# A change to a kernel

A Trainium2 kernel in raw Bass. Each change is traced through the code before it is run; then its result is given, and at the end why.

## The inputs

From the reference program:

~~~python
D_MODEL = 1024
BATCH = 1
SEQ = 512
DEPTH = 2
GLA_HEADS = 4
GLA_DK = 64
GLA_DV = 128
GLA_GATE_RANK = 16
GLA_GATE_TEMP = 16.0
GLA_CHUNK = 64
NSA_HEADS = 8
NSA_KV_GROUPS = 2
NSA_HPG = NSA_HEADS // NSA_KV_GROUPS
NSA_DH = 64
NSA_CMP_BLOCK = 32
NSA_CMP_STRIDE = 16
NSA_CMP_HIDDEN = 128
NSA_SEL_BLOCK = 64
NSA_TOPN = 16
NSA_WINDOW = 512
NSA_QBLOCK = 128
NSA_BRANCHES = 3
SGU_WIDTH = 2 * D_MODEL
SGU_GROUPS = 8
SGU_CHUNK = 128
FFN_HIDDEN = 4 * D_MODEL
NORM_EPS = 1e-6
NEG_BIG = -1e30
POS_BIG = 1e30
EVEN_PROJ_SIZES = (GLA_HEADS * GLA_DK, GLA_HEADS * GLA_DK, GLA_HEADS * GLA_DV, GLA_GATE_RANK, GLA_HEADS * GLA_DV, NSA_HEADS * NSA_DH, NSA_KV_GROUPS * NSA_DH, NSA_KV_GROUPS * NSA_DH, NSA_KV_GROUPS * NSA_DH, NSA_KV_GROUPS * NSA_DH, NSA_KV_GROUPS * NSA_DH, NSA_KV_GROUPS * NSA_DH, NSA_HEADS * NSA_BRANCHES)
EVEN_PROJ_WIDTH = sum(EVEN_PROJ_SIZES)
EVEN_MIX_WIDTH = GLA_HEADS * GLA_DV + NSA_HEADS * NSA_DH
DEPTH_2 = 1
HEAD_DIM = 64
N_HEADS_B = 4
def setup_inputs(seed=0):
    out = dict(first_inputs(seed))
    for name, value in second_inputs(seed + 1).items():
        if name != "x":
            out[name + "_2"] = value
    return out
def setup_inputs(seed=0):
    import zlib
    import numpy as np
    out = dict(_drawn_inputs(seed))
    spreads = {}
    factors = {'nsa_gate_b': 4.701,
     'o_ln_g': 3.8,
     'o_ln_b': 8.0,
     'b_ada_2': 6.216,
     'norm_mix_2': 8.0,
     'norm_ffn_2': 8.0,
     'norm_final_2': 2.781}
    for name, (base, spread) in spreads.items():
        noise = np.random.default_rng([zlib.crc32(name.encode()), seed]).standard_normal(out[name].shape)
        drawn = base * np.exp(spread * noise) if base else spread * noise
        out[name] = jnp.asarray(drawn.astype(out[name].dtype))
    for name, factor in factors.items():
        out[name] = (out[name] * factor).astype(out[name].dtype)
    return out
~~~

## The kernel

This version passes the check below. Parts that the changes do not touch are left out, as marked.

~~~python
from contextlib import ExitStack
import numpy as np
import concourse.bass as bass
from concourse import mybir
F32 = mybir.dt.float32
F32R = mybir.dt.float32r
I32 = mybir.dt.int32
ALU = mybir.AluOpType
ACT = mybir.ActivationFunctionType
AX = mybir.AxisListType
P = 128
SEQ, D = 512, 1024
NT = SEQ // P
# ... lines 14 to 17 left out
HD = 64
GQ, GK, GV, GLR, GR, NQ, KC = 0, 256, 512, 1024, 1040, 1552, 2064
KS, VS, KW, VW, NG = 2320, 2448, 2576, 2704, 2832
GLA_HEADS, CH = 4, 64
# ... lines 22 to 33 left out
        self.engine, self.semaphore, self.n = engine, semaphore, 0
# ... lines 35 to 64 left out
def program(nc, A, out):
    S, N_TILES, N_UNITS = plan()
# ... lines 67 to 81 left out
    with ctx:
# ... lines 83 to 127 left out
        W_, M_, R_, E_, X_, Y_ = 0, 4, 20, 24, 34, 66
# ... lines 129 to 138 left out
        e_t = place("e_t", [P, 8, SEQ], Y_)
# ... lines 140 to 142 left out
        o_gla = place("o_gla", [P, 4, SEQ], Y_ + 36)
        g_v = place("g_v", [P, NT, 512], Y_ + 44)
        v_sw = place("v_sw", [P, NT, 4, HD], Y_ + 52)
# ... lines 146 to 154 left out
        v_cmp = place("v_cmp", [P, NT, 2, HD], W_)
# ... lines 156 to 159 left out
        am = place("am", [P, 2, 2, P], E_ + 8)
        cum = place("cum", [P, 2, SEQ], M_)
        t1 = place("t1", [P, 2, SEQ], M_ + 4)
        state = place("state", [P, 2, 8, P], M_ + 8)
        gn_square = place("gn_square", [P, 4, SEQ], M_ + 8)
# ... lines 165 to 168 left out
        cmp_w2 = place("cmp_w2", [P, 2, HD], R_ + 1.5)
# ... lines 170 to 215 left out
        ps = ctx.enter_context(nc.psum_tensor("ps", [P, 8, 512], F32))
# ... lines 217 to 231 left out
        act_chain, dve_chain, pool_chain = sem("act_chain"), sem("dve_chain"), sem("pool_chain")
# ... lines 233 to 238 left out
        gla_a, gla_am, gla_ket, gla_ds, gla_s, gla_o, gla_oe = (sem(x) for x in (
            "gla_a", "gla_am", "gla_ket", "gla_ds", "gla_s", "gla_o", "gla_oe"))
        gn_sq, gn_mm, gn_ms, gn_rs, gn_spread, gn_done = (sem(x) for x in (
            "gn_sq", "gn_mm", "gn_ms", "gn_rs", "gn_spread", "gn_done"))
# ... lines 243 to 298 left out
        def e_unit(x):
            return {1: (1, 0), 2: (0, 1)}.get(x, divmod(x, 2))
# ... lines 301 to 354 left out
        def _(sp):
# ... lines 356 to 447 left out
            ends = [(t, slice(0, D)) for t in range(3)] + [(3, slice(0, D // 2)), (3, slice(D // 2, D))]
# ... lines 449 to 453 left out
        def _(pool):
# ... lines 455 to 475 left out
            chain.link(nc.gpsimd.affine_select(out=gla_mask[:, CH:P], in_=gla_mask[:, CH:P], compare_op=ALU.is_ge,
                                               fill=0.0, base=-CH, pattern=[[0, CH]], channel_multiplier=1))
            nc.gpsimd.memset(am[:, :, :, :], 0.0)
# ... lines 479 to 488 left out
            nc.gpsimd.memset(keep[:, 0:SEQ:CH], 0.0).then_inc(e_masks, 1)
            pool.wait_ge(cmp_mm, 1)
            nc.gpsimd.memset(v_cmp[:, :, :, :], 0.0).then_inc(e_masks, 1)
            for hd in range(GLA_HEADS):
                pool.wait_ge(bank_free, 4 + DENSE_E + hd + 1)
                pool.wait_ge(gn_done, hd + 1)
                nc.gpsimd.tensor_tensor(o_gla[:, hd, :], o_gla[:, hd, :], e_t[:, 4 + hd, :], ALU.mult).then_inc(gla_value, 1)
# ... lines 496 to 541 left out
        def _(act):
            chain = Chain(act, act_chain)
            def split_hi(n, slot, arrived, used):
# ... lines 545 to 547 left out
                nc.scalar.activation(w_hi[:, slot, :], w_raw[:, slot, :], ACT.Copy).then_inc(w_hi_ready, 1)
# ... lines 549 to 572 left out
            def square_m(t, e, src, dst):
                c = e % 16
                return nc.scalar.activation(dst, src, ACT.Square, scale=1.0 / 32.0, accum_out=ss[:, c:c + 1])
# ... lines 576 to 583 left out
            def first_hi():
                for k in range(DK):
                    act.wait_ge(xt_done, k + 1)
                    nc.scalar.activation(x_hi[:, k, :], ps[:, k, :], ACT.Copy, scale=col_gain[:, 0, k:k + 1]).then_inc(x_hi_ready, 1)
            def turned_hi(p, a):
                for k in range(DK):
# ... lines 590 to 596 left out
                    elif p >= 4:
                        value = work[:, k // 2 % 2, 0:256]
                        chain.link(nc.scalar.activation(value, src, ACT.Identity, scale=gain, bias=col_bias[:, p - 4, k:k + 1]))
                        nc.scalar.activation(dst, value, ACT.Copy).then_inc(x_hi_ready, 1)
                    else:
                        nc.scalar.activation(dst, src, ACT.Copy, scale=gain).then_inc(x_hi_ready, 1)
# ... lines 603 to 606 left out
            def post(pass_no, e, partial, h_before, p):
# ... lines 608 to 620 left out
                def head_split_hi(i):
                    act.wait_ge(w_loaded[(n + i) % 2], loaded(n + i))
                    nc.scalar.activation(head_hi[p, i][:, :], w_raw[:, (n + i) % 2, :], ACT.Copy).then_inc(w_hi_ready, 1)
# ... lines 624 to 641 left out
            def copy_sum(pass_no):
                for t in range(NT):
                    act.wait_ge(mm_done, sum_done(pass_no, t))
                    nc.scalar.activation(m[:, t, :], bank_pair(t), ACT.Copy).then_inc(acc_free, 1)
# ... lines 646 to 661 left out
            nc.scalar.activation(small[:, 0:1], h[:, 0, 0:1], ACT.Copy).then_inc(bank_free, 4)
# ... lines 663 to 669 left out
            cload(w_gate[HD:HD + RANK, :], A["gla_w_gate"][0], e_loaded)
# ... lines 671 to 674 left out
            def take_in(x):
# ... lines 676 to 679 left out
                if name == "small" and f == 0:
                    o = nc.scalar.activation(f_row[HD:P, :], src[HD:P, :], ACT.Copy)
                elif name == "small":
                    turned_gates = src[:, 0:NT * 32].rearrange("p (t c) -> p t c", t=NT)
                    o = nc.scalar.activation(branch_gate[:, :, :], turned_gates[:, :, 32 - NG_COLS:32], ACT.Copy)
                elif name == "gq":
                    o = nc.scalar.activation(e_t[:, f, :], src, ACT.Copy, scale=HD ** -0.5)
                elif name == "gk":
                    o = nc.scalar.activation(e_t[:, 2 + f, :], src, ACT.Copy)
                elif name in ("gv0", "gv1"):
                    c = 256 * (name == "gv1")
                    o = nc.scalar.activation(g_v[:, 2 * f:2 * f + 2, c:c + 256], src.rearrange("p (t c) -> p t c", t=2), ACT.Copy)
                elif name == "kc":
                    for g in range(2):
                        lo = ps[g * HD:(g + 1) * HD, bank_, :]
                        nc.scalar.activation(x_c[0:HD, 2 * f + g, :], lo, ACT.Copy)
                        o = nc.scalar.activation(x_c[HD:P, 2 * f + g, 0:SEQ - 1], lo[:, 1:SEQ], ACT.Copy)
                elif name in ("nq0", "nq1"):
                    for z in range(2):
                        r = slice(z * HD, (z + 1) * HD)
                        nc.scalar.activation(nq_s[r, 4 * (name == "nq1") + 2 * f + z, :], ps[r, bank_, :], ACT.Copy,
                                             scale=HD ** -0.5).then_inc(heads_hi, 1)
                    return
                elif name == "ks_kw":
                    if f == 0:
                        act.wait_ge(gla_mm, 2)
                    for g in range(2):
                        r, other = slice(g * HD, (g + 1) * HD), slice((1 - g) * HD, (2 - g) * HD)
                        nc.scalar.activation(key_hi[f][g][r, :], ps[r, bank_, :], ACT.Copy).then_inc(heads_hi, 1)
                        nc.scalar.activation(key_hi[f][g][other, :], ps[r, bank_, :], ACT.Copy).then_inc(heads_hi, 1)
                    return
                else:
                    if f == 0:
                        act.wait_ge(bank_free, 4 + 18)
                    o = nc.scalar.activation(v_sw[:, 2 * f:2 * f + 2, :, :], src.rearrange("p (t x d) -> p t x d", t=2, x=4),
                                             ACT.Copy)
                o.then_inc(bank_free, 1)
            def gate_logs():
                for b_ in range(2):
                    act.wait_ge(gla_mm, b_ + 1)
                    chain.link(nc.scalar.activation(cum[:, b_, :], ps[:, 6 + b_, :], ACT.Identity, bias=b_gate[:, b_:b_ + 1]))
                    chain.link(nc.scalar.activation(t1[:, b_, :], cum[:, b_, :], ACT.Abs))
                    chain.link(nc.scalar.activation(t1[:, b_, :], t1[:, b_, :], ACT.Exp, scale=-1.0))
                for b_ in range(2):
                    nc.scalar.activation(t1[:, b_, :], t1[:, b_, :], ACT.Ln, bias=1.0).then_inc(gla_pre, 1)
            def decays():
                for b_ in range(2):
                    act.wait_ge(gla_log, b_ + 1)
                    nc.scalar.activation(chunk_decay[:, b_, :], cum[:, b_, CH - 1:SEQ:CH], ACT.Exp)
                    chain.link(nc.scalar.activation(t1[:, b_, :], cum[:, b_, :], ACT.Exp))
                    nc.scalar.activation(cum[:, b_, :], cum[:, b_, :], ACT.Exp, scale=-1.0)
                    nc.scalar.activation(k_end[:, b_, :], k_end[:, b_, :], ACT.Exp).then_inc(gla_exp, 1)
            def keep_k_end(v):
                act.wait_ge(gla_am, v + 1)
                nc.scalar.activation(k_end_t[:, v % 2, :], ps[:, 3, P:2 * P], ACT.Copy).then_inc(gla_ket, 1)
            def keep_o(v):
                b_, t = divmod(v, 4)
                act.wait_ge(gla_o, v + 1)
                if v == 0:
                    act.wait_ge(cmp_x_ready, 2)
# ... lines 740 to 746 stand in the diff
                nc.scalar.activation(part, part, ACT.Exp).then_inc(cmp_exped, 1)
            def cmp_keep(w):
                act.wait_ge(cmp_turned, w + 1)
                nc.scalar.activation(cmp_pt[:, 4 * w:4 * w + 4, :], ps[:, 7, :].rearrange("p (h q) -> p h q", h=4),
                                     ACT.Copy).then_inc(cmp_kept, 1)
            def cmp_copy(w):
# ... lines 753 to 763 stand in the diff
            def in_between(x):
                if x == 1:
                    gate_logs()
                if x == 4:
                    decays()
                if x == 5:
                    act.wait_ge(gates_added, 1)
                    nc.scalar.activation(branch_gate[:, :, :], branch_gate[:, :, :], ACT.Sigmoid).then_inc(gates_added, 1)
                    act.wait_ge(e_masks, 1)
                if 7 <= x < 15:
                    keep_k_end(x - 7)
                if x == 12:
                    act.wait_ge(cmp_mm, 1)
                    nc.scalar.activation(cmp_hid[:, :, 0:CMP_N], ps[:, 7, 0:4 * CMP_N].rearrange("p (c n) -> p c n", c=4),
                                         ACT.Gelu_apprx_tanh).then_inc(cmp_act, 1)
                if x == 13:
                    act.wait_ge(e_masks, 2)
                    act.wait_ge(cmp_mm, 2)
                    nc.scalar.activation(k_cmp[:, :, :], ps[:, 7, 128:192].rearrange("p (g c) -> p g c", g=2), ACT.Copy)
                    for t in range(NT):
                        r = slice(32 * t, 32 * t + 32)
                        o = nc.scalar.activation(v_cmp[r, t, :, :], ps[r, 7, 192:320].rearrange("p (g c) -> p g c", g=2), ACT.Copy)
                    o.then_inc(cmp_act, 1)
                if x == 14:
                    cmp_copy(0)
# ... lines 789 to 798 stand in the diff
                if x == 18:
                    cmp_keep(1)
            st = S["e_in"]
            for x in range(DENSE_E):
                if x == 1:
                    split_hi(2, 0, loaded(2), 1)
                elif x % 2 == 0 and x > 2:
                    n = x // 2 + 1
                    split_hi(n, n % 2, loaded(n), x)
                ahead_of(x)
                take_in(x)
                in_between(x)
            def n_stat(u):
                return att_stat[:, u % 2, :]
            def n_exp(u, z):
                it, t, half = N_UNITS_E[u]
                nk = P * (t + 1)
                act.wait_ge(n_maxed, 2 * u + z + 1)
                if u >= 2:
                    act.wait_ge(n_turned, 2 * (u - 2) + z + 1)
                nc.scalar.activation(n_prob[:, u % 2, z, 0:nk], ps[:, 2 * (u % 2) + z, 0:nk], ACT.Exp, scale=-1.0,
                                     bias=n_stat(u)[:, z:z + 1], accum_out=n_stat(u)[:, 2 + z:3 + z]).then_inc(n_exped, 1)
            def n_copy(u, z):
                it, t, half = N_UNITS_E[u]
                nk = P * (t + 1)
                act.wait_ge(n_turned, 2 * u + z + 1)
                if u >= 3:
                    act.wait_ge(n_valued, 2 * ((u - 3) // 2) + z + 1)
                nc.scalar.activation(n_prob_t[u % 3][:, z, 0:nk], ps[:, 4 + 2 * z, 0:nk], ACT.Copy).then_inc(n_copied, 1)
            def take_r(x):
                act.wait_ge(mm_done, x + 1)
                nc.scalar.activation(e_t[:, 4 + x - DENSE_E, :], ps[:, 7, :], ACT.Tanh, scale=0.5).then_inc(r_tanh, 1)
            def gla_high(hd):
                act.wait_ge(gla_value, hd + 1)
                nc.scalar.activation(gla_hi[:, hd, :], o_gla[:, hd, :], ACT.Copy).then_inc(gla_hi_ready, 1)
            def split_hi_part(n, part):
                if part == 0:
                    act.wait_ge(w_loaded[n % 2], loaded(n))
                    act.wait_ge(mm_done, 2 * (n - 1))
                c = slice(part * TILE // 2, (part + 1) * TILE // 2)
                o = nc.scalar.activation(w_hi[:, n % 2, c], w_raw[:, n % 2, c], ACT.Copy)
                if part:
                    o.then_inc(w_hi_ready, 1)
            for u in range(2):
                n_exp(u, 0)
                n_exp(u, 1)
# ... lines 845 to 858 left out
            for hd in range(GLA_HEADS):
# ... lines 860 to 900 left out
            def y_high(f):
                act.wait_ge(y_value, f + 1)
                nc.scalar.activation(y_hi[:, f, :], work[:, f % 2, :], ACT.Copy).then_inc(y_hi_ready, 1)
# ... lines 904 to 908 left out
            for i in range(st.count):
# ... lines 910 to 915 left out
                if i == 2:
                    for half in range(2):
                        act.wait_ge(ws_mm, half + 1)
                        nc.scalar.activation(w_st[:, 4 * half:4 * half + 4, :].rearrange("p g t -> p (g t)"),
                                             ps[:, 4 + half, :], ACT.Copy).then_inc(ws_copied, 1)
                if i == 4:
                    for half in range(2):
                        act.wait_ge(ws_mm, half + 3)
                        nc.scalar.activation(w_sum[:, 4 * half:4 * half + 4, :].rearrange("p g t -> p (g t)"),
                                             ps[:, 6 + half, :], ACT.Copy).then_inc(ws_copied, 1)
# ... lines 926 to 939 left out
            for i in range(6):
                if i > 1:
                    split_next(st, i, 0, i // 2)
                for f in range(2):
# ... lines 944 to 952 left out
                    nc.scalar.activation(dst, src, ACT.Copy, scale=HD ** -0.5 if u < 6 else 1.0).then_inc(bank_free, 1)
            def copy_v(name, i, q, it, first_col):
                st = S[name]
                split_next(st, i, q, it)
                for f in range(2):
                    act.wait_ge(mm_done, st.done + 2 * i + f + 1)
                    nc.scalar.activation(v_ab[:, 2 * f:2 * f + 2, first_col:first_col + 256],
                                         ps[:, (st.unit + 2 * i + f) % 4, :].rearrange("p (t c) -> p t c", t=2),
                                         ACT.Copy).then_inc(bank_free, 1)
            copy_v("s_va", 0, 0, 0, 0)
            def keep_far(x):
# ... lines 964 to 967 left out
                nc.scalar.activation(s_prob[:, x % 2, :].rearrange("p (r j) -> p r j", r=4),
                                     ps[:, (st.unit + 2 + x) % 4, :].rearrange("p (j r) -> p r j", r=4),
                                     ACT.Copy).then_inc(bank_free, 1)
            def take_far(x):
                act.wait_ge(far_turned, x + 1)
                nc.scalar.activation(v_ab[:, :, 256 + P * x:256 + P * (x + 1)],
                                     ps[:, 4 + x, :].rearrange("p (r c) -> p r c", r=4), ACT.Copy).then_inc(far_ready, 1)
# ... lines 975 to 992 left out
            def copy_turned(u):
# ... lines 994 to 999 left out
                nc.scalar.activation(s_prob_t[:, s, 0:n], ps[:, 2 + s, 0:n], ACT.Copy).then_inc(a_copied, 1)
            def take_filled(j):
# ... lines 1002 to 1011 left out
                elif name == "s_qkb":
                    nc.scalar.activation(q_kb[:, 2 * i + f, :], src, ACT.Copy,
                                         scale=HD ** -0.5 if i == 0 else 1.0).then_inc(bank_free, 1)
                elif kind == "straight":
                    nc.scalar.activation(v_ab[:, 2 * f:2 * f + 2, 768:1024], src.rearrange("p (t c) -> p t c", t=2),
                                         ACT.Copy).then_inc(bank_free, 1)
# ... lines 1018 to 1055 left out
            for f in range(DK):
                act.wait_ge(y_value, 16 + f + 1)
                nc.scalar.activation(mg_hi[:, f, :], gate_of(f), ACT.Copy).then_inc(y_hi_ready, 1)
# ... lines 1059 to 1089 left out
            first, second = slice(0, D // 2), slice(D // 2, D)
# ... lines 1091 to 1097 left out
        def _(dve):
# ... lines 1099 to 1207 left out
                normed(t, t)
            first_lo()
            split_counted(1)
            def gate_sums():
                dve.wait_ge(e_masks, 1)
                for b_ in range(2):
                    dve.wait_ge(gla_pre, b_ + 1)
                    chain.link(nc.vector.tensor_scalar(cum[:, b_, :], cum[:, b_, :], 0.0, None, ALU.min))
                    chain.link(nc.vector.tensor_tensor(cum[:, b_, :], cum[:, b_, :], t1[:, b_, :], ALU.subtract))
                    chain.link(nc.vector.tensor_scalar(cum[:, b_, :], cum[:, b_, :], 1.0 / 16.0, None, ALU.mult))
                    chain.link(nc.vector.tensor_tensor_scan(cum[:, b_, :], keep[:, :], cum[:, b_, :], 0.0,
                                                            ALU.mult, ALU.add))
                    c3 = cum[:, b_, :].rearrange("p (n c) -> p n c", c=CH)
                    nc.vector.tensor_tensor(k_end[:, b_, :].rearrange("p (n c) -> p n c", c=CH),
                                            c3[:, :, CH - 1:CH].broadcast_to([P, 8, CH]), c3,
                                            ALU.subtract).then_inc(gla_log, 1)
            def decayed():
                dve.wait_ge(bank_free, 4 + 6)
                for b_ in range(2):
                    dve.wait_ge(gla_exp, b_ + 1)
                    nc.vector.tensor_tensor(e_t[:, b_, :], e_t[:, b_, :], t1[:, b_, :], ALU.mult)
                    chain.link(nc.vector.tensor_tensor(k_end[:, b_, :], k_end[:, b_, :], e_t[:, 2 + b_, :], ALU.mult))
                    nc.vector.tensor_tensor(e_t[:, 2 + b_, :], e_t[:, 2 + b_, :], cum[:, b_, :], ALU.mult).then_inc(gla_ops, 1)
            def cmp_blocks(step):
                x, part = divmod(step, 2)
                if step >= 2:
                    dve.wait_ge(cmp_step, step - 1)
                for g in range(2):
                    src = x_c[:, 2 * x + g, :].rearrange("p (c s) -> p s c", s=CMP_STRIDE)
                    o = nc.vector.tensor_tensor(
                        cmp_x[:, step % 2, :, g, :], src[:, 0:CMP_STRIDE:2, part:part + CMP_N],
                        cmp_pos[:, x, 8 * part:8 * part + 8].unsqueeze(2).broadcast_to([P, 8, CMP_N]), ALU.add)
                o.then_inc(cmp_x_ready, 1)
            def keep_causal(v):
                dve.wait_ge(gla_a, v + 1)
                if v >= 2:
                    dve.wait_ge(gla_o, v - 1)
                for j in range(2):
                    o = nc.vector.copy_predicated(am[:, v % 2, j, :], gla_mask[:, :].bitcast(I32),
                                                  ps[:, 3 + j, 0:P])
                o.then_inc(gla_am, 1)
            def next_states(v):
                b_, t = divmod(v, 4)
                dve.wait_ge(gla_ds, v + 1)
                for c in range(2 if t < 3 else 1):
# ... lines 1253 to 1259 stand in the diff
                part = cmp_p[:, 4 * w:4 * w + 4, :, :]
                dve.wait_ge(cmp_scored, w + 1)
                add = nc.vector.tensor_tensor(
                    part, ps[:, 7, :].rearrange("p (t h c) -> p h t c", h=4, t=NT),
                    cmp_add[:, :, :].unsqueeze(1).broadcast_to([P, 4, NT, 32]), ALU.add)
                chain.link(add)
                flat = part.rearrange("p h t c -> p (h t) c")
                chain.link(nc.vector.tensor_reduce(stat, flat, AX.X, ALU.max))
                nc.vector.tensor_tensor(flat, flat, stat.unsqueeze(2).broadcast_to([P, 16, 32]),
                                        ALU.subtract).then_inc(cmp_less, 1)
            def cmp_scale(w):
                stat = small[:, 32 + 16 * w:48 + 16 * w]
                part = cmp_p[:, 4 * w:4 * w + 4, :, :]
                flat = part.rearrange("p h t c -> p (h t) c")
                dve.wait_ge(cmp_exped, w + 1)
                chain.link(nc.vector.tensor_tensor(part, part, cmp_one[:, :, :].unsqueeze(1).broadcast_to([P, 4, NT, 32]),
                                                   ALU.mult))
                chain.link(nc.vector.tensor_reduce(stat, flat, AX.X, ALU.add))
                chain.link(nc.vector.tensor_scalar(stat, stat, 1e-30, None, ALU.max))
                chain.link(nc.vector.reciprocal(stat, stat))
                dve.wait_ge(gates_added, 2)
                chain.link(nc.vector.tensor_tensor(
                    stat.rearrange("p (h t) -> p h t", h=4), stat.rearrange("p (h t) -> p h t", h=4),
                    branch_gate[:, :, 12 * w:12 * w + 12:3].rearrange("p t h -> p h t"), ALU.mult))
                nc.vector.tensor_tensor(flat, flat, stat.unsqueeze(2).broadcast_to([P, 16, 32]),
                                        ALU.mult).then_inc(cmp_ready, 1)
            def gn_scale(hd):
                dve.wait_ge(gn_spread, hd + 1)
                nc.vector.scalar_tensor_tensor(o_gla[:, hd, :], o_gla[:, hd, :], gla_norm[:, hd:hd + 1], ps[:, 3 + hd, :],
                                               ALU.mult, ALU.mult).then_inc(gn_done, 1)
            def in_between(x):
                if x == 2:
                    gate_sums()
                if x == 3:
                    dve.wait_ge(e_loaded, 16 * 3)
                    dve.wait_ge(bank_free, 4 + 3)
                    nc.vector.tensor_tensor(branch_gate[:, :, :], branch_gate[:, :, :],
                                            gate_rows[:, :].unsqueeze(1).broadcast_to([P, NT, NG_COLS]),
                                            ALU.add).then_inc(gates_added, 1)
                if x == 5:
                    nc.vector.memset(state[:, :, 0, :], 0.0)
                    chain.link(nc.vector.memset(n_causal[:, 0:SEQ - P], 0.0))
                    nc.vector.tensor_copy(n_causal[:, SEQ - P:SEQ], causal[:, :])
                    decayed()
                if 7 <= x < 15:
# ... lines 1305 to 1325 left out
                if x == 19:
                    for hd in range(GLA_HEADS):
                        gn_scale(hd)
            def heads_low(x):
                bank_ = x % 3
                for z in range(2):
                    r, other = slice(z * HD, (z + 1) * HD), slice((1 - z) * HD, (2 - z) * HD)
                    hd = 2 * (x - 12) + z
                    dve.wait_ge(heads_hi, hd + 1)
                    o = nc.vector.scalar_tensor_tensor(nq_s[other, hd, :], ps[r, bank_, :], HD ** -0.5,
                                                       nq_s[r, hd, :].bitcast(F32), ALU.mult, ALU.subtract)
                o.then_inc(bank_free, 1)
            def keys_low(x):
                bank_, f = x % 3, x - 16
                for g in range(2):
                    r, other = slice(g * HD, (g + 1) * HD), slice((1 - g) * HD, (2 - g) * HD)
# ... lines 1342 to 1376 left out
            def n_take(pair):
                it, t, half = N_UNITS_E[2 * pair]
                toks = slice(t * P, (t + 1) * P)
                src, hi, lo = ps[:, 5, 0:P], nsa_hi[:, it, toks], nsa_lo[:, it, toks]
# ... lines 1381 to 1383 left out
            def gate_r(x):
# ... lines 1385 to 1388 left out
                nc.vector.scalar_tensor_tensor(e_t[:, 4 + hd, :], e_t[:, 4 + hd, :], 1.0, ps[:, 7, :],
                                               ALU.add, ALU.mult).then_inc(bank_free, 1)
            def gla_part(hd):
                dve.wait_ge(gla_hi_ready, hd + 1)
                nc.vector.tensor_tensor(gla_lo[:, hd, :], o_gla[:, hd, :], gla_hi[:, hd, :].bitcast(F32),
                                        ALU.subtract).then_inc(gla_ready, 1)
            def split_lo_part(n, part):
                dve.wait_ge(w_hi_ready, n + 1)
                c = slice(part * TILE // 2, (part + 1) * TILE // 2)
# ... lines 1398 to 1421 left out
            for hd in range(GLA_HEADS):
# ... lines 1423 to 1429 left out
            def mlp_up(l, part):
# ... lines 1431 to 1433 left out
                for i in range(st.count):
# ... lines 1435 to 1438 left out
                    for f in range(2):
                        taken(st, i, f)
                        blk = slice(i * 2 + f, i * 2 + f + 1)
# ... lines 1442 to 1580 left out
            def norm_rows(u):
# ... lines 1582 to 1586 left out
                nc.vector.tensor_scalar(o_rows[:, pair % 2, half * HD:(half + 1) * HD], ps[:, 4 + half, 0:HD],
# ... lines 1588 to 1594 left out
            def take_pair(pair):
                dil_, it, t, half = S_UNITS[2 * pair]
                blk, toks = (it if dil_ else 2 + it), slice(t * P, (t + 1) * P)
                src, hi, lo = ps[:, 5, P:2 * P] if dil_ else ps[:, 4, 0:P], yt_hi[:, blk, toks], yt_lo[:, blk, toks]
# ... lines 1599 to 1621 left out
            def split_half(n, part):
                if part == 0:
                    dve.wait_ge(w_hi_ready, n + 1)
                c = slice(part * TILE // 2, (part + 1) * TILE // 2)
# ... lines 1626 to 1742 left out
            whole, halves = slice(0, D), (slice(0, D // 2), slice(D // 2, D))
# ... lines 1744 to 1757 left out
        def _(pe):
# ... lines 1759 to 1776 left out
            def head_tile(p, st, i, a, first, between=None):
                n, toks, base = st.first + i, slice(256 * a, 256 * a + 256), x_base(p, a)
                hi, lo = head_by8(head_hi, p, i), head_by8(head_lo, p, i)
                pe.wait_ge(w_hi_ready, n + 1)
                if first:
# ... lines 1782 to 1785 left out
                    for k, f in ([(k, f) for f in range(2) for k in range(begun)] +
                                 [(k, f) for k in range(begun, DK) for f in range(2)]):
                        pe.wait_ge(x_ready, base + max(k + 1, begun + f if begun else 1))
                        o = mm3(ps[:, (st.unit + 2 * i + f) % 4, toks], hi[:, k, f * P:(f + 1) * P],
                                lo[:, k, f * P:(f + 1) * P], x_hi[:, k, toks], x_lo[:, k, toks],
# ... lines 1791 to 1794 left out
                for f in range(2):
                    dst, blk = ps[:, (st.unit + 2 * i + f) % 4, toks], slice(f * P, (f + 1) * P)
                    if a == 0:
                        pe.wait_ge(bank_free, st.unit + 2 * i + f + 1)
                    for k in range(DK):
                        nc.tensor.matmul(dst, hi[:, k, blk], x_hi[:, k, toks], start=(k == 0), stop=False)
                        nc.tensor.matmul(dst, hi[:, k, blk], x_lo[:, k, toks], start=False, stop=False)
# ... lines 1802 to 1804 left out
                for f in range(2):
                    dst, blk = ps[:, (st.unit + 2 * i + f) % 4, toks], slice(f * P, (f + 1) * P)
                    for k in range(DK):
                        o = nc.tensor.matmul(dst, lo[:, k, blk], x_hi[:, k, toks], start=False, stop=(k == DK - 1))
                    if a:
                        o.then_inc(mm_done, 1)
            def turned_tile(st, i, source=None, q=None, after=None):
# ... lines 1812 to 1814 left out
                for f in range(2):
                    b_ = (st.unit + 2 * (i if q is None else q) + f) % 4
                    pe.wait_ge(bank_free, i * 2 + (st.unit + f + 1))
                    blk = slice(f * P, (f + 1) * P)
# ... lines 1819 to 1833 left out
            def straight_tile(st, i, q):
# ... lines 1835 to 1837 left out
                for t in range(NT):
# ... lines 1839 to 1841 left out
                    for k in range(DK):
                        toks = slice(t * P, (t + 1) * P)
                        o = mm3(ps[:, b_, (t % 2) * 256:(t % 2) * 256 + 256], x_hi[:, k, toks], x_lo[:, k, toks],
# ... lines 1845 to 1881 left out
            def summed(name, pass_no, a_hi, a_lo, ready=None, base=0, by_token=False, before=None, order=(2, 3, 0, 1)):
                st = S[name]
                def part(i, t):
# ... lines 1885 to 1888 left out
                    s, toks = (st.first + i) % 2, slice(t * P, (t + 1) * P)
                    hi, lo = by2(w_hi, s), by2(w_lo, s)
                    for half in range(2):
                        for kk in range(2):
                            k, cols = i * 2 + kk, slice(half * 512, half * 512 + 512)
                            lo_part = a_lo[:, t, k * P:(k + 1) * P] if by_token else a_lo[:, k, toks]
                            o = mm3(ps[:, 2 * t + half, :], a_hi[:, k, toks], lo_part, hi[:, kk, cols], lo[:, kk, cols],
# ... lines 1896 to 1923 left out
            def dense(x, middle):
# ... lines 1925 to 1937 left out
                elif name in ("gv0", "gv1", "vs_vw"):
                    for t in (2 * f, 2 * f + 1):
                        for k in range(DK):
                            toks = slice(t * P, (t + 1) * P)
                            o = mm3(ps[:, bank_, (t % 2) * 256:(t % 2) * 256 + 256], x_hi[:, k, toks], x_lo[:, k, toks],
# ... lines 1943 to 1945 left out
                else:
                    blk = slice(f * P, (f + 1) * P) if name != "small" else slice(P, 2 * P)
# ... lines 1948 to 1962 left out
            def gate_scores():
                pe.wait_ge(e_loaded, 16 * 3)
                pe.wait_ge(bank_free, 4 + 1)
                for b_ in range(2):
                    nc.tensor.matmul(ps[:, 6 + b_, :], w_gate[HD:HD + RANK, b_ * P:(b_ + 1) * P], f_row[HD:HD + RANK, :],
                                     start=True, stop=True).then_inc(gla_mm, 1)
            def cmp_hidden(step):
                x, part = divmod(step, 2)
                if step == 0:
                    pe.wait_ge(cmp_loaded, 32)
                    pe.wait_ge(gla_pre, 2)
                pe.wait_ge(cmp_x_ready, step + 1)
                for a in range(8):
                    o = nc.tensor.matmul(ps[:, 7, 2 * CMP_N * x:2 * CMP_N * (x + 1)], cmp_w1[x][:, 8 * part + a, :],
                                         cmp_x[:, step % 2, a, :, :].rearrange("p g c -> p (g c)"),
                                         start=(part == 0 and a == 0), stop=(part == 1 and a == 7))
                o.then_inc(cmp_step if step < 3 else cmp_mm, 1)
            def cmp_keys():
                pe.wait_ge(cmp_act, 1)
                for g in range(2):
                    for half in range(2):
                        nc.tensor.matmul(ps[half * HD:(half + 1) * HD, 7, 128 + 32 * g:160 + 32 * g], cmp_w2[:, 0, :],
                                         cmp_hid[:, g, :], start=True, stop=True)
                for t in range(NT):
                    for g in range(2):
                        o = nc.tensor.matmul(ps[32 * t:32 * t + 32, 7, 192 + HD * g:192 + HD * (g + 1)], cmp_hid[:, 2 + g, :],
                                             cmp_w2[:, 1, :], start=True, stop=True)
                o.then_inc(cmp_mm, 1)
            def cmp_products(w):
                pe.wait_ge(cmp_act, 2)
                pe.wait_ge(bank_free, 4 + 14 + 2 * w)
                if w:
                    pe.wait_ge(cmp_less, w)
                for j in range(4):
                    o = nc.tensor.matmul(ps[32 * j:32 * j + 32, 7, :], k_cmp[:, w, :], nq_s[:, 4 * w + j, :].bitcast(F32),
                                         start=True, stop=True)
                o.then_inc(cmp_multiplied, 1)
            def cmp_scores(w):
                pe.wait_ge(cmp_copied, w + 1)
                for t in range(NT):
                    o = nc.tensor.transpose(ps[:, 7, t * P:(t + 1) * P], gn_sum[:, t * P:(t + 1) * P], ident[:, :])
                o.then_inc(cmp_scored, 1)
            def cmp_turn(w):
                pe.wait_ge(cmp_ready, w + 1)
                pe.wait_ge(cmp_less, 2)
                if w:
                    pe.wait_ge(cmp_kept, w)
                for j in range(4):
                    o = nc.tensor.transpose(ps[:, 7, j * P:(j + 1) * P],
                                            cmp_p[:, 4 * w + j, :, :].rearrange("p t c -> p (t c)"), ident[:, :])
                o.then_inc(cmp_turned, 1)
            def scores_gla(v):
                b_, t = divmod(v, 4)
                toks = slice(t * P, (t + 1) * P)
# ... lines 2017 to 2027 stand in the diff
                if v == 0:
                    pe.wait_ge(bank_free, 4 + 8)
                if v == 4:
                    pe.wait_ge(bank_free, 4 + 12)
                pe.wait_ge(gla_ket, v + 1)
                if v:
                    pe.wait_ge(gla_s, v)
                for c in range(2):
# ... lines 2036 to 2042 stand in the diff
            def o_gla_of(v):
# ... lines 2044 to 2065 stand in the diff
            def gn_spreads():
                pe.wait_ge(gn_rs, 1)
                for hd in range(GLA_HEADS):
                    r = slice(32 * hd, 32 * hd + 32)
# ... lines 2070 to 2083 stand in the diff
                dense(x, in_the_middle)
                if x == 1:
                    gate_scores()
                if 8 <= x < 16:
# ... lines 2088 to 2093 stand in the diff
                    cmp_keys()
                if x == 14:
                    cmp_products(0)
                if x == 16:
                    cmp_scores(1)
                if x in (17, 18):
                    cmp_turn(x - 17)
            def n_scores(u):
                it, t, half = N_UNITS_E[u]
                hd, g, nk, toks = 2 * it + half, it // 2, P * (t + 1), slice(t * P, (t + 1) * P)
                if u >= 2:
                    pe.wait_ge(n_exped, 2 * u - 2)
                elif u:
                    pe.wait_ge(gn_done, 1)
                else:
                    pe.wait_ge(bank_free, 4 + 18)
                for z in range(2):
                    dst = ps[:, 2 * (u % 2) + z, 0:nk]
                    nc.tensor.matmul(dst, nq_s[:, hd, toks], key_hi[z][g][:, 0:nk], start=True, stop=False)
                    nc.tensor.matmul(dst, nq_s[:, hd, toks], key_lo[z][g][:, 0:nk],
                                     start=False, stop=True).then_inc(n_scored, 1)
            def n_turn(u, z):
                it, t, half = N_UNITS_E[u]
                pe.wait_ge(n_scaled, 2 * u + z + 1)
                if u:
                    pe.wait_ge(n_copied, 2 * (u - 1) + z + 1)
                else:
                    pe.wait_ge(gn_done, 2 + 2 * z)
                for i in range(t + 1):
                    o = nc.tensor.transpose(ps[:, 4 + 2 * z, i * P:(i + 1) * P], n_prob[:, u % 2, z, i * P:(i + 1) * P], ident[:, :])
                o.then_inc(n_turned, 1)
            def n_values(pair, z):
                it, t, half = N_UNITS_E[2 * pair]
                g = it // 2
                pe.wait_ge(n_copied, 2 * (2 * pair + 1) + z + 1)
                if z == 0 and pair:
                    pe.wait_ge(n_taken, pair)
                for i in range(t + 1):
                    for half in range(2):
                        o = nc.tensor.matmul(ps[half * HD:(half + 1) * HD, 5, 0:P], v_sw[:, i, 2 * z + g, :],
                                             n_prob_t[(2 * pair + half) % 3][:, z, i * P:(i + 1) * P],
                                             start=(z == 0 and i == 0), stop=False)
                for half in range(2 * z):
                    o = nc.tensor.matmul(ps[half * HD:(half + 1) * HD, 5, 0:P], v_cmp[:, t, g, :], cmp_pt[:, 2 * it + half, :],
                                         start=False, stop=True)
                o.then_inc(n_valued, 1)
            def fill_r(x, k):
                i, f = divmod(x, 2)
# ... lines 2142 to 2145 left out
                hi, lo, blk = by8(w_hi, i % 2), by8(w_lo, i % 2), slice(f * P, (f + 1) * P)
# ... lines 2147 to 2155 left out
            def e_part(i, t):
                st = S["e_out"]
                pe.wait_ge(w_lo_ready, st.first + i + 1)
                s, toks = (st.first + i) % 2, slice(t * P, (t + 1) * P)
                hi, lo = by2(w_hi, s), by2(w_lo, s)
                src_hi, src_lo = (gla_hi, gla_lo) if E_OUT[i] < 2 else (nsa_hi, nsa_lo)
                for half in range(2):
                    for kk in range(2):
                        k, cols_ = (2 * E_OUT[i] + kk) % 4, slice(half * 512, half * 512 + 512)
                        o = mm3(ps[:, 2 * t + half, :], src_hi[:, k, toks], src_lo[:, k, toks], hi[:, kk, cols_], lo[:, kk, cols_],
# ... lines 2166 to 2263 left out
            def far_unit(x):
                st, (i, f) = S["s_va"], divmod(x + 2, 2)
# ... lines 2266 to 2269 left out
                hi, lo, blk = by8(w_hi, s), by8(w_lo, s), slice(f * P, (f + 1) * P)
# ... lines 2271 to 2286 left out
            def s_scores(u):
                s = u % 2
                dil_, it, t, half = S_UNITS[u]
                r, toks = slice(half * HD, (half + 1) * HD), slice(t * P, (t + 1) * P)
# ... lines 2291 to 2294 left out
                if not dil_:
                    n, hd = P * (t + 1), 2 * it + half
                    nc.tensor.matmul(ps[:, s, 0:n], q_kb[r, it, toks], q_kb[r, 2 + it, 0:n], start=True, stop=False)
# ... lines 2298 to 2301 left out
                nc.tensor.matmul(ps[:, s, 256 - n0:256], q_k[r, it, toks],
# ... lines 2303 to 2324 left out
            def s_values(u):
                s, pair = u % 2, u // 2
                dil_, it, t, half = S_UNITS[u]
                v = it * P + half * HD
# ... lines 2329 to 2334 left out
                for i in range(n0):
                    nc.tensor.matmul(ps[:, 4 + half, 0:HD], s_prob_t[:, s, i * P:(i + 1) * P],
                                     v_ab[:, t + 1 - n0 + i, v:v + HD], start=(i == 0), stop=False)
                for g in (1, 2):
                    for c in range(4):
                        lhs = s_prob_t[:, s, (n0 + g - 1) * P + 32 * c:(n0 + g - 1) * P + 32 * c + 32]
                        o = nc.tensor.matmul(ps[32 * c:32 * c + 32, 4 + half, 0:HD], lhs,
                                             v_ab[:, c, 256 * g + v:256 * g + v + HD], start=False, stop=(g == 2))
                o.then_inc(a_valued, 1)
            def pair_values(pair):
# ... lines 2345 to 2347 left out
                for i in range(t + 1):
                    for half in range(2):
                        v = 768 + it * P + half * HD
                        o = nc.tensor.matmul(ps[half * HD:(half + 1) * HD, 4, 0:P], v_ab[:, i, v:v + HD],
# ... lines 2352 to 2358 left out
            def fill(j, k):
# ... lines 2360 to 2369 left out
                if kind == "up":
                    if f == 0 and k == 0:
                        pe.wait_ge(a_taken, N_S // 4)
                    hi, lo, cols = by2(w_hi, s), by2(w_lo, s), slice(f * P, (f + 1) * P)
                    o = mm3(ps[:, bank_, :], hi[:, k, cols], lo[:, k, cols], yt_hi[:, k, :], yt_lo[:, k, :], k == 0, k == 1)
                elif kind == "straight":
                    for part in range(2):
                        t, kk = 2 * f + k // 4, 2 * (k % 4) + part
                        toks = slice(t * P, (t + 1) * P)
                        o = mm3(ps[:, bank_, (k // 4) * 256:(k // 4) * 256 + 256], x_hi[:, kk, toks], x_lo[:, kk, toks],
                                hi[:, kk, :], lo[:, kk, :], kk == 0, kk == DK - 1)
                else:
                    blk = slice(f * P, (f + 1) * P)
# ... lines 2383 to 2395 left out
            def pair_scores(pair):
                dil_, it, t, _ = S_UNITS[2 * pair]
                heads, toks = [(half, slice(half * HD, (half + 1) * HD)) for half in range(2)], slice(t * P, (t + 1) * P)
# ... lines 2399 to 2401 left out
                if not dil_:
                    n = P * (t + 1)
                    for s, r in heads:
                        nc.tensor.matmul(ps[:, s, 0:n], q_kb[r, it, toks], q_kb[r, 2 + it, 0:n], start=True, stop=False)
# ... lines 2406 to 2410 left out
                for s, r in heads:
                    nc.tensor.matmul(ps[:, s, 256 - n0:256], q_k[r, it, toks],
# ... lines 2413 to 2440 left out
            for name, first in (("s_upb", 2),):
# ... lines 2442 to 2445 left out
                for f in range(DK):
                    if f >= 4:
                        pe.wait_ge(bank_free, st.unit + f + 1)
                    cols = slice(f * P, (f + 1) * P)
# ... lines 2450 to 2478 left out
~~~

## The check

Each version is built for the chip and then run in the instruction-level simulator with its race detector on. The run must end, and the outputs must be finite and agree with the reference within bounds. A version can fail by a data race, a semaphore race, a deadlock, NaN or inf, wrong values, a read of memory that it has not written, or a refusal by the build. The simulator fills memory that was never written with NaN and refuses most reads of bytes that still belong to an earlier tile.

## Change 1, to the kernel above

~~~diff
--- before.py
+++ after.py
@@ -740,7 +740,7 @@
                 if v == 4:
                     act.wait_ge(cmp_x_ready, 4)
                 nc.scalar.activation(o_gla[:, 2 * b_:2 * b_ + 2, t * P:(t + 1) * P],
-                                     ps[:, 3:5, 3 * P:4 * P], ACT.Copy).then_inc(gla_oe, 1)
+                                     ps[:, 5:7, 0:P], ACT.Copy).then_inc(gla_oe, 1)
             def cmp_exp(w):
                 act.wait_ge(cmp_less, w + 1)
                 part = cmp_p[:, 4 * w:4 * w + 4, :, :]
@@ -753,11 +753,16 @@
                 act.wait_ge(cmp_multiplied, w + 1)
                 nc.scalar.activation(gn_sum[:, :], ps[:, 7, :], ACT.Copy).then_inc(cmp_copied, 1)
             def ahead_of(x):
-                if 9 <= x < 17:
-                    keep_o(x - 9)
+                if 10 <= x < 18:
+                    keep_o(x - 10)
                 if x == 16:
                     cmp_copy(1)
                 if x == 17:
+                    act.wait_ge(gla_oe, 8)
+                    for hd in range(GLA_HEADS):
+                        o = nc.scalar.activation(gn_square[:, hd, :], o_gla[:, hd, :], ACT.Square)
+                    o.then_inc(gn_sq, 1)
+                if x == 18:
                     act.wait_ge(gn_mm, 1)
                     nc.scalar.activation(gn_sum[:, :], ps[:, 4, :], ACT.Sqrt, scale=4.0 / P,
                                          bias=small[:, 21:22]).then_inc(gn_ms, 1)
@@ -789,10 +794,6 @@
                 if x == 15:
                     cmp_exp(0)
                 if x == 16:
-                    act.wait_ge(gla_oe, 8)
-                    for hd in range(GLA_HEADS):
-                        o = nc.scalar.activation(gn_square[:, hd, :], o_gla[:, hd, :], ACT.Square)
-                    o.then_inc(gn_sq, 1)
                     cmp_exp(1)
                 if x == 17:
                     cmp_keep(0)
@@ -1253,7 +1254,7 @@
                     n = 2 * t + c
                     chain.link(nc.vector.scalar_tensor_tensor(
                         state[:, b_, n + 1, :], state[:, b_, n, :], chunk_decay[:, b_, n:n + 1],
-                        ps[:, 5 + c, 0:P], ALU.mult, ALU.add))
+                        ps[:, 3 + c, 2 * P:3 * P], ALU.mult, ALU.add))
                 dve.sem_inc(gla_s, 1)
             def cmp_max(w):
                 stat = small[:, 32 + 16 * w:48 + 16 * w]
@@ -2017,11 +2018,12 @@
                 pe.wait_ge(gla_ops, 2)
                 if v:
                     pe.wait_ge(gla_ket, v)
-                if v >= 2:
-                    pe.wait_ge(gla_oe, v - 1)
                 for j in range(2):
                     r = slice(j * HD, (j + 1) * HD)
                     nc.tensor.matmul(ps[:, 3 + j, 0:P], e_t[r, 2 + b_, toks], e_t[r, b_, toks], start=True, stop=True)
+            def turn_gla(v):
+                b_, t = divmod(v, 4)
+                toks = slice(t * P, (t + 1) * P)
                 nc.tensor.transpose(ps[:, 3, P:2 * P], k_end[:, b_, toks], ident[:, :]).then_inc(gla_a, 1)
             def ds_gla(v):
                 b_, t = divmod(v, 4)
@@ -2036,7 +2038,7 @@
                     r = slice(c * CH, (c + 1) * CH)
                     for j in range(2):
                         hd = 2 * b_ + j
-                        o = nc.tensor.matmul(ps[j * HD:(j + 1) * HD, 5 + c, 0:P],
+                        o = nc.tensor.matmul(ps[j * HD:(j + 1) * HD, 3 + c, 2 * P:3 * P],
                                              k_end_t[r, v % 2, j * HD:(j + 1) * HD], g_v[r, t, hd * P:(hd + 1) * P],
                                              start=True, stop=True)
                 o.then_inc(gla_ds, 1)
@@ -2044,22 +2046,20 @@
                 b_, t = divmod(v, 4)
                 pe.wait_ge(gla_am, v + 1)
                 pe.wait_ge(gla_s, v + 1)
-                pe.wait_ge(gla_ket, min(v + 2, 8))
                 if v:
                     pe.wait_ge(gla_oe, v)
-                for j in range(2):
-                    hd = 2 * b_ + j
-                    nc.tensor.matmul(ps[:, 3 + j, 3 * P:4 * P], g_v[:, t, hd * P:(hd + 1) * P], am[:, v % 2, j, :],
-                                     start=True, stop=False)
                 for c in range(2):
                     for j in range(2):
                         r = slice(j * HD, (j + 1) * HD)
-                        o = nc.tensor.matmul(ps[:, 3 + j, 3 * P + c * CH:3 * P + (c + 1) * CH], state[r, b_, 2 * t + c, :],
-                                             e_t[r, b_, t * P + c * CH:t * P + (c + 1) * CH], start=False, stop=(c == 1))
+                        nc.tensor.matmul(ps[:, 5 + j, c * CH:(c + 1) * CH], state[r, b_, 2 * t + c, :],
+                                         e_t[r, b_, t * P + c * CH:t * P + (c + 1) * CH], start=(c == 0), stop=False)
+                for j in range(2):
+                    hd = 2 * b_ + j
+                    o = nc.tensor.matmul(ps[:, 5 + j, 0:P], g_v[:, t, hd * P:(hd + 1) * P], am[:, v % 2, j, :],
+                                         start=False, stop=True)
                 o.then_inc(gla_o, 1)
             def gn_sums():
                 pe.wait_ge(gn_sq, 1)
-                pe.wait_ge(gla_ket, 8)
                 for hd in range(GLA_HEADS):
                     o = nc.tensor.matmul(ps[32 * hd:32 * hd + 32, 4, :], ones[:, 0:32], gn_square[:, hd, :], start=True, stop=True)
                 o.then_inc(gn_mm, 1)
@@ -2070,14 +2070,10 @@
                     nc.tensor.matmul(ps[:, 3 + hd, :], ident[r, 32 * hd:32 * hd + 1].broadcast_to([32, P]), gn_sum[r, :],
                                      start=True, stop=True).then_inc(gn_spread, 1)
             def in_the_middle(x):
-                if 9 <= x < 17:
-                    o_gla_of(x - 9)
                 if x == 15:
                     cmp_scores(0)
                 if x == 16:
                     cmp_products(1)
-                if x == 17:
-                    gn_sums()
                 if x == 19:
                     gn_spreads()
             for x in range(DENSE_E):
@@ -2088,6 +2084,12 @@
                     ds_gla(x - 8)
                 if 7 <= x < 15:
                     scores_gla(x - 7)
+                if 9 <= x < 17:
+                    o_gla_of(x - 9)
+                if 7 <= x < 15:
+                    turn_gla(x - 7)
+                if x == 17:
+                    gn_sums()
                 if 9 <= x < 13:
                     cmp_hidden(x - 9)
                 if x == 13:
~~~

### Trace

**Step 1. The hunks.**
1. `keep_o` (ACT) reads `ps[:, 5:7, 0:P]` instead of `ps[:, 3:5, 3P:4P]`.
2. `ahead_of`: `keep_o(v)` moves to x = v+10, the Square block to x = 17 and the Sqrt block to x = 18 (`gla_oe`, `gn_sq`, `gn_mm`, `gn_ms`).
3. `in_between` (ACT): the Square block leaves x = 16.
4. `next_states` (DVE) reads `ps[:, 3+c, 2P:3P]` instead of `ps[:, 5+c, 0:P]`.
5. `scores_gla` loses `wait_ge(gla_oe, v-1)`. The transpose with the `gla_a` increment becomes `turn_gla`.
6. `ds_gla` writes banks 3+c, columns 256:384.
7. `o_gla_of` loses `wait_ge(gla_ket, min(v+2, 8))`, writes banks 5+j, columns 0:128, and puts the state matmuls first. `gn_sums` loses `wait_ge(gla_ket, 8)`.
8. `in_the_middle` loses `o_gla_of` and `gn_sums`.
9. After `dense(x)` PE issues `ds_gla(x-8)`, `scores_gla(x-7)`, `o_gla_of(x-9)`, `turn_gla(x-7)`, `gn_sums` (x = 17), `cmp_hidden`.

**Step 2. Banks 3 and 4 with `ds_gla` moved in.**
- Does `ds_gla(v)` write while bank 3 or 4 is read for unit v? It waits `gla_ket >= v+1`, and `keep_k_end(v)` waits `gla_am >= v+1`. So the DVE read in `keep_causal(v)` and the ACT read in `keep_k_end(v)` have both finished. It also waits `gla_s >= v`, which covers `next_states(v-1)`.
- `next_states(v)` waits `gla_ds >= v+1` before it reads.

**Step 3. `scores_gla(v+1)` against `next_states(v)`.**
- At x = 8, PE issues `ds_gla(0)`, which raises `gla_ds` to 1. The next PE work is `scores_gla(1)`.
- The only printed waits of `scores_gla(1)` are `gla_ops >= 2` and `gla_ket >= 1`. The second is the wait `ds_gla(0)` has just passed, so neither holds PE back.
- `scores_gla(1)` therefore writes `ps[:, 3, 0:P]` and `ps[:, 4, 0:P]` straight behind `ds_gla(0)`.
- The increment `gla_ds = 1` also releases DVE into `next_states(0)`, which reads `ps[:, 3, 256:384]` and then `ps[:, 4, 256:384]` on all 128 partitions.
- Does any wait on `gla_s` stand between the two? At x = 8 `o_gla_of` is not called (`9 <= x`), so `turn_gla(1)` also writes `ps[:, 3, P:2P]` with no wait. The first wait `gla_s >= 1` comes at x = 9, in `ds_gla(1)`.
- Can DVE's program order close it? An order inside the DVE queue does not hold PE back. `gla_ket >= 1` implies only `gla_am >= 1`, that is `keep_causal(0)`. `next_states(0)` cannot precede that, because it needs `gla_ds >= 1`, which follows `gla_ket >= 1`.
- Middle trip, x = 11: `ds_gla(3)` waits `gla_s >= 3` and `scores_gla(4)` waits `gla_ket >= 4`. `next_states(3)` runs only c = 0 because t = 3, and reads bank 3 unordered with `scores_gla(4)`. `o_gla_of(2)` waits only `gla_s >= 3`, so `turn_gla(4)` is unordered as well.
- Last pair, x = 14: `scores_gla(7)` against `next_states(6)`, with the same gap.
- The columns are disjoint (0:256 against 256:384). The Trainium skill, "PSUM — Partial Sum Buffer", states that two engines on one bank and quadrant collide even at disjoint columns, and that PSUM must be guarded by bank and quadrant, not by address.
- Before the change `next_states` read banks 5 and 6, so the gap was harmless. Now a PE write and a DVE read of banks 3 and 4 have nothing ordering them, first at x = 8. This is a PSUM bank conflict.

**Step 4. Banks 5 and 6 under `o_gla_of`.**
- `o_gla_of(v)` waits `gla_oe >= v`, so `keep_o(v-1)` has finished reading. `keep_o(v)` waits `gla_o >= v+1`.
- Bank 6 was read by `gate_logs` at x = 1. `scores_gla` waits `gla_ops >= 2`, which follows `gla_exp`, `gla_log` and `gla_pre`. That closes the earlier use.
- Written-bits: c = 0 has `start=True` and clears bank 5+j. The output `ps[:, 5+j, ...]` spans 128 partitions, so all four quadrants are cleared. c = 1 has `start=False` on columns 64:128, finds the bits clear and overwrites. The `g_v`/`am` matmul then adds over 0:128. No other matmul enters banks 5 and 6 inside the group, so the sum is the old one.
- Row tiles: j = 0 uses rows 0:64 and writes bank 5, j = 1 uses rows 64:128 and writes bank 6. The closing matmul uses all 128 rows. Whether the detector objects to that is not stated in the Trainium skill.

**Step 5. The removed waits.**
- `gla_oe >= v-1` in `scores_gla` guarded the `keep_o` reads of banks 3 and 4. Those reads now target banks 5 and 6.
- `gla_ket >= min(v+2, 8)` guarded `o_gla_of` writing bank 3, which it no longer writes.
- `gla_ket >= 8` in `gn_sums`: `ds_gla(7)` at x = 15 waits `gla_ket >= 8` earlier on PE. `o_gla_of(7)` at x = 16 waits `gla_s >= 8`, so DVE has left banks 3 and 4 before `gn_sums` writes bank 4.

**Step 6. Deadlock.**
- `o_gla_of(v)` at PE x = v+9 needs `keep_o(v-1)`, which stands in `ahead_of(v+9)`, before `take_in(v+9)`. That call needs `gla_o >= v`, issued at PE x = v+8.
- `keep_o(v)` at ACT x = v+10 needs only PE step v+9.
- `keep_o(0)` at x = 10 also waits `cmp_x_ready >= 2`, and `keep_o(4)` at x = 14 waits for 4. Both now come one step later than before, so these waits are easier to meet.
- `turn_gla(x-7)` stands behind `o_gla_of(x-9)`, which needs `gla_am` and `gla_s >= x-8`, that is `next_states(x-9)` from the step before. The DVE call order (lines 1305 to 1325) is left out, so a cycle there cannot be tested.
- End of the chain: `o_gla_of(7)` at PE 16, `keep_o(7)` and the Squares in `ahead_of(17)`, `gn_sums` after `dense(17)`, Sqrt in `ahead_of(18)`, `gn_spreads` inside `dense(19)`. The printed waits all point backwards. The place where DVE raises `gn_rs` is also left out.

**Step 7. SBUF aliases.**
- `gn_square` overlays `state` at M_+8. The Squares wait `gla_oe >= 8`, which follows `gla_o = 8` and so every matmul that reads `state`.
- `gn_sum` is written by `cmp_copy(1)` at ACT 16 and read by `cmp_scores(1)` at PE 16. The Sqrt waits `gn_mm >= 1`, raised by a later PE matmul. The Trainium skill, "TensorE: Matmul & The Clock Gate", states that matmuls complete in program order, which closes this.
- `am[:, v % 2]`: `keep_causal(v)` waits `gla_o >= v-1` before it overwrites.

**Step 8. Weighing.** The values, the written-bits and the removed waits hold. The printed waits form no cycle, though part of the DVE order is left out. The remaining fault is step 3: `scores_gla(1)` and `turn_gla(1)` write banks 3 and 4 with no wait on `gla_s`, while `next_states(0)` reads those banks. The missing order exists on every schedule, from x = 8 to x = 14, before any later item is reached. The version could pass only if the detector tracked PSUM by byte rather than by bank. The forecast is a data race in the form of a PSUM bank conflict.

Verdict before the run: it fails with a data race (chance of passing: 7 in 100).

### Result

The version failed with a data race.

~~~text
PsumBankConflict: PSUM bank conflict (core 0): Activation READ(ps) and the earlier DVE READ(ps) both use PSUM bank 3, partitions 0-31, and nothing orders them: the earlier instruction is DVE instruction #50 and engine Activation is only synchronized with DVE instructions through #49.
Prior Instruction I-3595 : DVE TensorScalarPtr wait:S[gla_ds]>=1 out=[dt.float32@state_set+128:[[2048, 128], [1, 128]]] in=[dt.float32@state_set:[[2048, 128], [1, 128]], dt.float32@chunk_decay_set:[[16, 128], [1, 1]], dt.float32@ps_set+1792:[[4096, 128], [1, 128]]] op0=AluOpType.mult reverse0=False op1=AluOpType.add reverse1=False apply_transpose=False is_tensor_scalar_addr=False is_scalar_tensor_tensor=True is_tensor_tensor_scan=False negate_second_output=False  update:S[dve_chain]++1
Current Instruction I-1335 : ACT Activation wait:S[gla_am]>=2 out=[dt.float32@k_end_t_set+128:[[256, 128], [1, 128]]] in=[dt.float32@ps_set+1664:[[4096, 128], [1, 128]], 0, 1, 0] func=ActivationFunctionType.Copy  update:S[gla_ket]++1
~~~

## Trying a fix

ACT I-1335 is `keep_k_end(1)`: it waits `gla_am` >= 2 and reads bank 3 from column 128 (1664 = 3*512+128). DVE #50, I-3595, is `next_states(0)`, c = 0, now at column 256 (1792). ACT knows DVE only through #49, likely the end of `keep_causal(1)`, so DVE runs that first. The moved `ps[:, 3 + c, 2 * P:3 * P]` read set the fault off; step 3's missing order against PE shares the root. Making `scores_gla(1)` wait for `gla_s` >= 1 would deadlock: `next_states(0)` stands behind `keep_causal(1)`, which needs `turn_gla(1)`. A repair must hold `ds_gla(v)` until `keep_k_end(v+1)` has read, and hold `scores_gla(v+2)` until `next_states(v)` has. Ordering PE fits DVE's order and needs no left-out line.

~~~diff
--- before.py
+++ after.py
@@ -2019,4 +2019,6 @@
                 if v:
                     pe.wait_ge(gla_ket, v)
+                if v >= 2:
+                    pe.wait_ge(gla_s, v - 1)
                 for j in range(2):
                     r = slice(j * HD, (j + 1) * HD)
@@ -2032,5 +2034,5 @@
                 if v == 4:
                     pe.wait_ge(bank_free, 4 + 12)
-                pe.wait_ge(gla_ket, v + 1)
+                pe.wait_ge(gla_ket, min(v + 2, 8))
                 if v:
                     pe.wait_ge(gla_s, v)
@@ -2081,6 +2083,4 @@
                 if x == 1:
                     gate_scores()
-                if 8 <= x < 16:
-                    ds_gla(x - 8)
                 if 7 <= x < 15:
                     scores_gla(x - 7)
@@ -2089,4 +2089,6 @@
                 if 7 <= x < 15:
                     turn_gla(x - 7)
+                if 8 <= x < 16:
+                    ds_gla(x - 8)
                 if x == 17:
                     gn_sums()
~~~

Banks 3 and 4 now alternate strictly: scores and turn, DVE read, ACT read, `ds_gla`, `next_states`, next scores. `ds_gla(6)` and `ds_gla(7)` both need count 8, which `keep_k_end(7)` gives. The new risk is deadlock: PE step x now waits for DVE and ACT work of the same step before `cmp_hidden`. That holds if `keep_causal` comes before any comparable wait in the left-out DVE lines, which is likely. The reordered accumulation in banks 5 and 6 remains a smaller risk. Chance of passing: 81 in 100.

The patched version passed the check.

The run confirms the repair as a whole in the simulator; the patched version was not run on a chip, and no hunk was tested alone. The patch cures the fault and gives up `ds_gla(v)` ahead of `scores_gla(v+1)`. "step 3's missing order against PE" is false: `turn_gla(1)` raises `gla_a` for `keep_causal(1)`, ahead of `next_states(0)`. "must hold" is too strong: ordering both reads either way suffices. The deadlock forecast guessed at left-out lines.

## Why change 1 failed

The rule comes from the message and the Trainium skill, "PSUM — Partial Sum Buffer": two engines on one bank and quadrant collide, reads against reads and disjoint columns included. On a chip an overlap raises `PSUM_COLLISION`, status 1004, and readers mostly get wrong data. Before the change `next_states` read banks 5 and 6, which `keep_k_end` never touches, so the two needed no order.

The trace in hindsight. The outcome was reached by a wrong cause: Step 3 blamed PE writes against a DVE read, while the message names two reads, by ACT and DVE. Step 3 is false at "have nothing ordering them", and Step 8's "missing order exists on every schedule" falls with it. The middle trip (x = 11) and last pair (x = 14) are likely ordered in the same way, if the left-out DVE lines keep one order on every trip. Step 3 set DVE's program order aside because it does not hold PE back. With `keep_causal(1)` first, that order instead holds `next_states(0)` until PE has written. Step 2 checked only the waits around the write of `ds_gla(v)`, never `keep_k_end(v+1)` against `next_states(v)`. Step 3's bank rule did decide the case. The patched version keeps the matmul order of Step 4, so its pass settles the row-tile doubt in the simulator. It also ran without deadlock, though with a different PE order from the one Step 6 traced.

To carry over. When a matmul output and its reader move into a PSUM bank that other stages use, pair the moved write and the moved read each with every access of that bank by another engine, reads included and the next loop trip included. For each pair, find the waits and queue order that put one access before the other, in either direction.
